# A change to a kernel

A Trainium2 kernel in raw Bass. Each change is traced through the code before it is run; then its result is given, and at the end why.

## The inputs

From the reference program:

~~~python
D_MODEL = 1024
BATCH = 1
SEQ = 128
DEPTH = 2
DEC_BATCH = 1
DEC_SEQ = 256
PAST_LEN = 128
GRID_W = 64
A_WIDTH = D_MODEL // 4
B_WIDTH = D_MODEL // 4
C_WIDTH = D_MODEL // 2
MIX_WIDTH = A_WIDTH + B_WIDTH + C_WIDTH
N_HEADS_ATTN = 8
HEAD_DIM = C_WIDTH // N_HEADS_ATTN
POOL_WINDOWS = (2, 4, 8, 16)
N_POOL_GROUPS = 4
POOL_GROUP_C = B_WIDTH // N_POOL_GROUPS
NA_ROWS_MAX = 8
NA_COLS = 16
NA_QB = NA_COLS
NA_KB = 2 * NA_COLS
PEER_HEADS = 8
PEER_KEYS = 128
PEER_EXPERTS = PEER_KEYS * PEER_KEYS
PEER_TOPK = 16
PEER_QDIM = 256
PEER_HALF = PEER_QDIM // 2
PEER_CHUNK = 128
IN_COLS = 3 * A_WIDTH + B_WIDTH + 3 * C_WIDTH
IN_SPLITS = [A_WIDTH, 2 * A_WIDTH, 3 * A_WIDTH, 3 * A_WIDTH + B_WIDTH,
             3 * A_WIDTH + B_WIDTH + C_WIDTH, 3 * A_WIDTH + B_WIDTH + 2 * C_WIDTH]
N_MOD = 6
EPS = 1e-6
NEG_INF = -1e30
kernel_name = 'hybrid_conv_pool_natten_peer_diffusion_step'
_drawn_inputs = setup_inputs
def setup_inputs(seed: int = 0) -> dict:
    key = jax.random.key(seed)
    ks = jax.random.split(key, 21)
    nrm = jax.random.normal
    f32 = jnp.float32
    D = D_MODEL
    return {
        'x_prompt': nrm(ks[0], (BATCH, SEQ, D), f32),
        'x_sample': nrm(ks[1], (DEC_BATCH, DEC_SEQ, D), f32),
        'c': nrm(ks[2], (DEC_BATCH, D), f32),
        'cache_k': nrm(ks[3], (DEC_BATCH, DEPTH, N_HEADS_ATTN, PAST_LEN, HEAD_DIM), f32),
        'cache_v': nrm(ks[4], (DEC_BATCH, DEPTH, N_HEADS_ATTN, PAST_LEN, HEAD_DIM), f32),
        'c_ctx': nrm(ks[5], (D,), f32),
        'norm1_g': 1.0 + 0.1 * nrm(ks[6], (DEPTH, D), f32),
        'norm2_g': 1.0 + 0.1 * nrm(ks[7], (DEPTH, D), f32),
        'w_ada': nrm(ks[8], (DEPTH, D, N_MOD * D), f32) * (0.5 * D ** -0.5),
        'b_ada': 0.02 * nrm(ks[9], (DEPTH, N_MOD * D), f32),
        'w_in': nrm(ks[10], (DEPTH, D, IN_COLS), f32) * D ** -0.5,
        'conv_w': nrm(ks[11], (DEPTH, 3, A_WIDTH), f32) * 3 ** -0.5,
        'pool_w': nrm(ks[12], (DEPTH, N_POOL_GROUPS, POOL_GROUP_C, POOL_GROUP_C), f32) * POOL_GROUP_C ** -0.5,
        'pool_scale': 1.0 + 0.1 * nrm(ks[13], (DEPTH, B_WIDTH), f32),
        'rpb': 0.1 * nrm(ks[14], (DEPTH, N_HEADS_ATTN, 2 * NA_ROWS_MAX - 1, 2 * NA_COLS - 1), f32),
        'w_out': nrm(ks[15], (DEPTH, MIX_WIDTH, D), f32) * MIX_WIDTH ** -0.5,
        'peer_wq': nrm(ks[16], (DEPTH, D, PEER_HEADS * PEER_QDIM), f32) * D ** -0.5,
        'peer_subkeys': nrm(ks[17], (DEPTH, PEER_HEADS, 2, PEER_KEYS, PEER_HALF), f32) * PEER_HALF ** -0.5,
        'peer_u': nrm(ks[18], (DEPTH, PEER_EXPERTS, D), f32) * D ** -0.5,
        'peer_v': nrm(ks[19], (DEPTH, PEER_EXPERTS, D), f32) * 0.5,
        'final_g': 1.0 + 0.1 * nrm(ks[20], (D,), f32),
    }
def setup_inputs(seed=0):
    import zlib
    import numpy as np
    out = dict(_drawn_inputs(seed))
    spreads = {}
    factors = {'rpb': 7.575}
    for name, (base, spread) in spreads.items():
        noise = np.random.default_rng([zlib.crc32(name.encode()), seed]).standard_normal(out[name].shape)
        drawn = base * np.exp(spread * noise) if base else spread * noise
        out[name] = __import__('jax').numpy.asarray(drawn.astype(out[name].dtype))
    for name, factor in factors.items():
        out[name] = (out[name] * factor).astype(out[name].dtype)
    return out
~~~

## The kernel

This version passes the check below. Parts that the changes do not touch are left out, as marked.

~~~python
from contextlib import ExitStack
import numpy as np
import concourse.bass as bass
from concourse import mybir
F32 = mybir.dt.float32
F32R = mybir.dt.float32r
U32 = mybir.dt.uint32
BF16 = mybir.dt.bfloat16
ALU = mybir.AluOpType
ACT = mybir.ActivationFunctionType
AX = mybir.AxisListType
P = 128
D = 1024
KC = D // P
DEPTH = 2
TCTX, TLAT = 128, 256
T = TCTX + TLAT
TB = T // P
SEGS = ((0, TCTX), (TCTX, T))
EPS = 1e-6
WCOLS = 256
AW = D // 4
CW = D // 2
NH, HD = 8, 64
SCALE = HD ** -0.5
# ... lines 26 to 29 left out
PAD = 8
PW = T + 4 * PAD
SEG_AT = (PAD, TCTX + 3 * PAD)
# ... lines 33 to 35 left out
G = 4
NG = NB // G
NEG = -3.0e38
ROW_ADA, ROW_G1, ROW_G2, ROW_PS, ROW_CONV, ROW_FG, NROWS = 0, 48, 56, 64, 66, 72, 80
SH1, SC1, GT1, SH2, SC2, GT2 = (KC * i for i in range(6))
C_ID, C_ONE, C_IOTA, C_RCNT = 0, 128, 256, 384
NCONST = C_RCNT + 2 * T
# ... lines 43 to 51 stand in the diff
WR = 4
AR = 4
U_PER = NB // 2
V_PER = 2 * NG
SP_OUT0, SP_WQ0 = 2 * N_IN, 2 * (N_IN + N_OUT)
# ... lines 57 to 64 stand in the diff
PIECES = 8
GATE_PIECES = {0: (0, 1, 2), 1: (3, 4, 5), 2: (6, 7)}
TAIL_PIECES = {2: (3,), 3: (4,)}
ROUTE_STEPS = 16
BASE = 16512
class Signal:
    def __init__(self, nc, ctx, name, per, credit=0):
        self.sem = ctx.enter_context(nc.semaphore(name))
        self.per, self.credit = per, credit
    def at(self, l, k):
        return l * self.per + (self.credit + k)
class Chain:
    def __init__(self, eng, sig, base, per):
        self.eng, self.sem, self.base, self.per, self.n = eng, sig.sem, base, per, 0
    def then(self, ins, passed=None):
        self.n += 1
        ins.then_inc(self.sem, 1)
        self.eng.wait_ge(self.sem, self.base + self.n)
        if passed is not None:
            self.eng.sem_inc(passed.sem, 1)
    def close(self):
        assert self.n == self.per, (self.n, self.per)
def build(nc, x_t, c_t, c_rows, vecs_t, w_ada, w_mod, w_in, w_out, w_q, subkeys_t, u_t, v_t, bias_t, pool_t, ck_t, cv_t, consts,
          y_t, k_t, v_n):
    ctx = ExitStack()
    place = [BASE]
    def at(name, shape, dtype=F32, offset=None):
        size = (2 if dtype == BF16 else 4) * int(np.prod(shape[1:]))
        if offset is None:
            offset = place[0]
            place[0] += -(-size // 32) * 32
        assert offset + size <= nc.sbuf_usable_end, (name, offset + size)
        return nc.alloc_sbuf_tensor_at(name, list(shape), dtype, offset=offset)
# ... lines 98 to 102 left out
    vecs = at("vecs", [P, NROWS])
# ... lines 104 to 111 left out
    h_hi = at("h_hi", [P, KC, T], F32R)
    h_lo = at("h_lo", [P, KC, T], F32R)
    u_hi = at("u_hi", [P, 2, KC, P], F32R)
    u_lo = at("u_lo", [P, 2, KC, P], F32R)
    arena = place[0]
    branch = at("branch", [P, 6, T])
    pool_in = at("pool_in", [P, 2, PW])
    pool_s = at("pool_s", [P, 2, PW])
    pool_r = at("pool_r", [P, 2, PW])
    pool_d = at("pool_d", [P, 2, T])
    conv_u = at("conv_u", [P, 2, T])
    qT = at("qT", [P, 4, T])
    kT = at("kT", [P, 4, T])
    vN = at("vN", [P, TB, CW])
# ... lines 126 to 131 stand in the diff
    mod_raw = at("mod_raw", [P, 8 * P])
# ... lines 133 to 138 stand in the diff
    s_sb = at("s_sb", [P, HP, NK])
    s_all = at("s_all", [P, TB - 1, HP, NK])
# ... lines 141 to 155 left out
    place[0] = hidden_end
# ... lines 157 to 167 left out
    ps = ctx.enter_context(nc.psum_tensor([P, 8, 512], F32))
# ... lines 169 to 171 left out
    ones = cst[:, C_ONE:C_ONE + P]
    iota = cst[:, C_IOTA:C_IOTA + P]
    def S(name, per, credit=0):
        return Signal(nc, ctx, name, per, credit)
# ... lines 176 to 181 left out
    vec_rdy = S("vec_rdy", 1)
    w_ld = [S(f"w_ld{i}", 16 * FILLS) for i in range(WR)]
    mix_ld = S("mix_ld", 16)
    w_used = S("w_used", W_PER[0])
    sq_rdy = S("sq_rdy", 2 * KC)
# ... lines 187 to 193 left out
    ada_evac = S("ada_evac", 2)
    ada_tr = S("ada_tr", 2)
    mods_rdy = S("mods_rdy", 2)
    mods_ch = S("mods_ch", 2)
    sh_rdy = S("sh_rdy", 3 * 4)
# ... lines 199 to 206 stand in the diff
    pad_rdy = S("pad_rdy", 1)
    poolw_ld = S("poolw_ld", 16)
# ... lines 209 to 216 stand in the diff
    nmax_rdy = S("nmax_rdy", NU)
    exp_rdy = S("exp_rdy", NU, credit=3)
    pr_rdy = S("pr_rdy", NU)
    t_mm = S("t_mm", NU)
    t_evac = S("t_evac", NU, credit=2)
    o_mm = S("o_mm", NU)
    o_evac = S("o_evac", NU, credit=1)
    xo_mm = S("xo_mm", KC)
    xo_evac = S("xo_evac", KC, credit=2)
# ... lines 226 to 251 left out
    NV = 2 * NB
# ... lines 253 to 271 left out
    block = ctx.enter_context(nc.Block())
    def seg_cols(v):
        return slice(SEGS[v][0], SEGS[v][1])
    def ada_tile(slot):
# ... lines 276 to 282 stand in the diff
    def split_source(l, M):
        return wring[:, split_tile(l, M) % WR, :, (M % 2) * P:(M % 2 + 1) * P]
    def mods_wait(eng, l, which):
        if l == 0:
            eng.wait_ge(mods_rdy.sem, which + 1)
# ... lines 288 to 308 left out
    def _(sp):
        for sig in g_st:
            sp.sem_inc(sig.sem, sig.credit)
        for sig in act_st:
            sp.sem_inc(sig.sem, sig.credit)
        sp.dma_start(cst[:], consts[:, 0:C_RCNT]).then_inc(const_ld.sem, 16)
        sp.dma_start(c_in[:], c_t).then_inc(c_ld.sem, 16)
        sp.dma_start(vec_all[:], vecs_t).then_inc(vec_ld.sem, 16)
# ... lines 317 to 328 stand in the diff
                if n < WR:
                    sp.wait_ge(vlo_rdy.sem, vlo_rdy.at(l, G * (n + 1 - WR)))
                else:
                    sp.wait_ge(w_used.sem, w_used.at(l, n + 1 - WR))
# ... lines 333 to 339 left out
            for n in range(WR):
                sp.wait_ge(w_used.sem, w_used.at(l, W_PER[l] + n + 1 - WR))
# ... lines 342 to 416 left out
        for pair in range(4):
# ... lines 418 to 422 left out
    def _(pool):
        nc.gpsimd.memset(silu_c[:], 0.0).then_inc(zero_rdy.sem, 1)
        def next_modulation():
# ... lines 426 to 451 left out
            pool.sem_inc(next_mods_rdy.sem, 1)
        for l in range(DEPTH):
            pool.wait_ge(xa_evac.sem, xa_evac.at(l, 0))
            pool.sem_inc(pool_passed.sem, 1)
            pool.dma_start(rcnt[:].rearrange("p b t -> p (b t)"), consts[:, C_RCNT:]).then_inc(mix_ld.sem, 16)
            nc.gpsimd.memset(pool_in[:], 0.0).then_inc(pad_rdy.sem, 1)
            pool.dma_start(pool_blk[:], pool_t[l]).then_inc(poolw_ld.sem, 16)
# ... lines 459 to 465 stand in the diff
            pool.wait_ge(kv_st.sem, kv_st.at(l, 32))
            pool.sem_inc(pool_passed.sem, 1)
            if l == 0:
                next_modulation()
    @block.tensor
    def _(pe):
        for sig in (gq_mm, h_mm, v_mm):
            pe.sem_inc(sig.sem, sig.credit)
# ... lines 474 to 480 stand in the diff
        for l in range(DEPTH):
            pe.wait_ge(silu_rdy.sem, 1)
# ... lines 483 to 486 left out
            def modulation(n, t, banks):
                tile_in(n)
                w = ada_tile(n % WR)
                cols, half = divmod(t, 2)
                out = slice((cols % 4) * P, (cols % 4 + 1) * P)
                for k in range(KC // 2):
                    for j in range(4):
                        last = nc.tensor.matmul(ps[32 * j:32 * j + 32, banks[cols // 4], out],
                                                silu_c[:, half * (KC // 2) + k], w[:, k, j * P:(j + 1) * P],
                                                start=(half == 0 and k == 0),
                                                stop=(half == 1 and k == KC // 2 - 1))
                last.then_inc(w_used.sem, 1)
            def modulation_turned(part_, banks):
                pe.wait_ge(ada_evac.sem, ada_evac.at(l, part_ + 1))
                for i, bank in enumerate(banks):
                    for k in range(4):
                        at_ = (4 * i + k) * P
                        last = nc.tensor.transpose(ps[:, bank, k * P:(k + 1) * P], mod_raw[:, at_:at_ + P], ident)
                last.then_inc(ada_tr.sem, 1)
            if l == 0:
                for n in range(N_ADA1):
                    modulation(n, n, (6,))
# ... lines 509 to 535 stand in the diff
                    for k in range(KC):
# ... lines 537 to 554 stand in the diff
                q = qT[rows, head // 2, q_cols]
                pe.wait_ge(exp_rdy.sem, exp_rdy.at(l, n - 2))
                bank = s_bank(n)
                if b == 0:
                    nc.tensor.matmul(ps[:, bank, 0:P], q, kT[rows, head // 2, 0:TCTX], start=True, stop=True) \
# ... lines 560 to 566 left out
            scores(0)
            scores(1)
# ... lines 569 to 578 stand in the diff
                    pe.wait_ge(t_evac.sem, t_evac.at(l, n - 1))
                    for k in range(blocks):
                        last = nc.tensor.transpose(ps[:, 2 + n % 2, k * P:(k + 1) * P],
                                                   pr[:, n % 3, k * P:(k + 1) * P], ident)
                    last.then_inc(t_mm.sem, 1)
                if n >= 1:
                    m = n - 1
                    head, b, blocks, _ = unit(m)
                    pair = slice((head // 2) * P, (head // 2 + 1) * P)
                    values = [vN[:, 0, pair]] if b == 0 else [vN[:, 1, pair], vN[:, 2, pair], cV[:, pair]]
                    pe.wait_ge(t_evac.sem, t_evac.at(l, m + 1))
                    pe.wait_ge(o_evac.sem, o_evac.at(l, m))
# ... lines 591 to 594 left out
            pe.wait_ge(o_evac.sem, o_evac.at(l, NU))
            column_blocks(SP_OUT0, KC, xo_mm, xo_evac, 1,
                          after=lambda m: sums(2 * l + 1, [m - 2] if m >= 2 else []))
# ... lines 598 to 600 left out
            def route_scores(tb):
                for n in range(4):
# ... lines 603 to 610 left out
                    if tb == TB - 1 and n % 2:
                        pe.wait_ge(sc_mm.sem, sc_mm.at(l, 4 * tb + n + 1))
                        pe.sem_inc(w_used.sem, 1)
# ... lines 614 to 646 left out
            def unit_step(i, n, last_units):
# ... lines 648 to 650 left out
                pe.wait_ge(vlo_rdy.sem, M + (1 + vlo_rdy.credit))
# ... lines 652 to 655 left out
                for tb in range(TB):
                    cols = slice(tb * P, (tb + 1) * P)
# ... lines 658 to 664 left out
            pe.sem_inc(pe_passed.sem, 1)
# ... lines 666 to 675 left out
        sums(2 * DEPTH, range(KC))
    @block.scalar
# ... lines 678 to 693 stand in the diff
            nc.scalar.copy(u_hi[:, M % 2], split_source(l, M)).then_inc(ch_rdy.sem, 1)
        def norm(N, l, which):
            if which is not None:
                mods_wait(act, l, which)
            for pair in range(4):
                k = 2 * pair
                act.wait_ge(xn_rdy.sem, N * 4 + (pair + 1))
                if which is None:
                    last = nc.scalar.activation(h[:, k], h[:, k], ACT.Copy, scale=vecs[:, ROW_FG + k:ROW_FG + k + 1])
                else:
                    shift = (SH1, SH2)[which]
                    for v in range(2):
                        last = nc.scalar.activation(h[:, k, seg_cols(v)], h[:, k, seg_cols(v)], ACT.Identity,
                                                    scale=gs[l][:, which, k, v:v + 1],
                                                    bias=mods[l][:, shift + k, v:v + 1])
                last.then_inc(h_rdy.sem, 1)
                if which is not None:
                    act.wait_ge(h_rdy.sem, N * 4 + (pair + 1))
                    act.wait_ge(hv_rdy.sem, N * 4 + (pair + 1))
# ... lines 713 to 717 left out
        for l in range(DEPTH):
# ... lines 719 to 721 left out
            nc.scalar.copy(vecs[:], vec_all[:, l]).then_inc(vec_rdy.sem, 1)
            root(2 * l)
            if l == 0:
                act.wait_ge(w_used.sem, w_used.at(l, N_ADA1))
                nc.scalar.copy(mod_raw[:, 0:4 * P], ps[:, 6]).then_inc(ada_evac.sem, 1)
# ... lines 727 to 775 stand in the diff
                    act.wait_ge(t_mm.sem, t_mm.at(l, m + 1))
                    if m >= 2:
                        act.wait_ge(o_mm.sem, o_mm.at(l, m - 1))
                    nc.scalar.copy(prT[:, m % 2].rearrange("p k q -> p (k q)")[:, 0:cols],
                                   ps[:, 2 + m % 2, 0:cols]).then_inc(t_evac.sem, 1)
                if n >= 2:
                    m = n - 2
                    head, _, _, q_cols = unit(m)
                    rows = slice((head % 2) * HD, (head % 2 + 1) * HD)
# ... lines 785 to 797 stand in the diff
            for m in range(HP):
                act.wait_ge(pq_mm.sem, pq_mm.at(l, m + 1))
                nc.scalar.copy(pq[:, m], ps[:, m % 2, 0:T]).then_inc(pq_evac.sem, 1)
                if m < HP - 2:
                    columns_high(l, SP_WQ0 + 2 + m)
            for tb in range(TB):
                to = s_sb if tb == 0 else s_all[:, tb - 1]
# ... lines 805 to 808 left out
            def hidden_step(jb, s, split=True, gelu=True):
                J = l * NB + (jb * 8 + s)
                if gelu:
                    p = (s - 1) % AR
                    act.wait_ge(h_mm.sem, J + h_mm.credit)
# ... lines 814 to 816 left out
                if split:
# ... lines 818 to 820 left out
                    act.wait_ge(h_mm.sem, J + h_mm.credit)
# ... lines 822 to 825 left out
            def last_gelu(jb):
                act.wait_ge(h_mm.sem, l * NB + (jb * 8 + h_mm.credit))
                act.wait_ge(act_st[AR - 1].sem, act_st[AR - 1].at(l, 0) + (jb * (8 // AR) - 1) * 16)
                nc.scalar.activation(act_h[:, AR - 1], ps[:, 7, 0:T], ACT.Gelu_apprx_tanh).then_inc(gelu_rdy.sem, 1)
# ... lines 830 to 886 left out
    def _(dve):
        for sig in (xo_evac, vlo_rdy, xa_evac):
            dve.sem_inc(sig.sem, sig.credit)
        V = nc.vector
        def norm(N, which, before=None):
# ... lines 892 to 932 left out
        for l in range(DEPTH):
            def modulation(which, banks, scale, gain):
                dve.wait_ge(ada_tr.sem, ada_tr.at(l, which + 1))
                dve.wait_ge(vec_rdy.sem, vec_rdy.at(l, 1))
                ch = Chain(dve, mods_ch, mods_ch.at(l, which), 1)
                for i, bank in enumerate(banks):
                    rows = slice(16 * (which + i), 16 * (which + i + 1))
                    last = V.tensor_tensor(mods[0][:, rows], ps[:, bank].rearrange("p (j v) -> p j v", v=32)[:, :, 0:2],
                                           vecs[:, rows].unsqueeze(2).to_broadcast([P, 16, 2]), ALU.add)
                ch.then(last)
                ch.close()
                V.scalar_tensor_tensor(gs[0][:, which], mods[0][:, scale:scale + KC], 1.0,
                                       vecs[:, gain:gain + KC].unsqueeze(2).to_broadcast([P, KC, 2]),
# ... lines 946 to 953 stand in the diff
                V.tensor_tensor(u_lo[:, M % 2], split_source(l, M), u_hi[:, M % 2].bitcast(F32), ALU.subtract) \
                    .then_inc(cl_rdy.sem, 1)
            def ahead():
                if l == 0:
                    modulation(0, (6,), SC1, ROW_G1)
                columns_low(0)
                columns_low(1)
# ... lines 961 to 1018 stand in the diff
                    head, b, _, _ = unit(n)
                    keys = P if b == 0 else KEYS
                    dve.wait_ge(s_mm.sem, s_mm.at(l, n + 1))
# ... lines 1022 to 1037 stand in the diff
                    dve.wait_ge(exp_rdy.sem, exp_rdy.at(l, m + 1))
# ... lines 1039 to 1045 stand in the diff
                add_gated(l, GT1, k % 2, k, xo_evac)
                columns_low(SP_OUT0 + 2 + k)
            norm(2 * l + 1, 1)
            for pair in range(4):
# ... lines 1050 to 1061 left out
            with dve.Fori(0, TB) as tb:
# ... lines 1063 to 1066 left out
                dve.sem_inc(dve_passed.sem, 1)
# ... lines 1068 to 1268 left out
def column_tiles(w, n):
    return w.reshape(DEPTH, KC, P, -1, n).transpose(0, 3, 2, 1, 4).reshape(DEPTH, -1, P, KC * n)
def laid_out(x_prompt, x_sample, c, cache_k, cache_v, c_ctx, norm1_g, norm2_g, w_ada, b_ada, w_in, conv_w, pool_w,
             pool_scale, rpb, w_out, peer_wq, peer_subkeys, peer_u, peer_v, final_g):
    x_t = np.concatenate([x_prompt[0], x_sample[0]]).T.reshape(KC, P, T).transpose(1, 0, 2)
    c_t = np.stack([c_ctx, c[0]]).reshape(2, KC, P).transpose(2, 0, 1)
    rows = [np.concatenate([b_ada[l], norm1_g[l], norm2_g[l], pool_scale[l], conv_w[l].reshape(-1), final_g])
            for l in range(DEPTH)]
    vecs_t = np.stack(rows).reshape(DEPTH, NROWS, P).transpose(2, 0, 1)
    ada = w_ada[0].reshape(2, KC // 2, P, 12, 512).transpose(3, 0, 2, 1, 4).reshape(24, P, -1)
    mod = w_ada[1].reshape(D, N_MOD, 2, P).transpose(1, 3, 2, 0).reshape(N_MOD, P, -1)
    c_rows = np.stack([c_ctx, c[0]]).reshape(1, 2 * D)
# ... lines 1281 to 1284 left out
    for g in range(4):
        half = slice((g % 2) * 64, (g % 2) * 64 + 64)
# ... lines 1287 to 1293 stand in the diff
OUTS = [("y_t", (P, KC, T)), ("k_t", (DEPTH, P, 4, TCTX)), ("v_n", (DEPTH, TCTX, CW))]
def kernel(**inputs):
# ... lines 1296 to 1315 left out
~~~

## The check

Each version is built for the chip and then run in the instruction-level simulator with its race detector on. The run must end, and the outputs must be finite and agree with the reference within bounds. A version can fail by a data race, a semaphore race, a deadlock, NaN or inf, wrong values, a read of memory that it has not written, or a refusal by the build. The simulator fills memory that was never written with NaN and refuses most reads of bytes that still belong to an earlier tile.

## Change 1, to the kernel above

~~~diff
--- before.py
+++ after.py
@@ -43,9 +43,17 @@
 N_ADA1, N_ADA2, N_IN, N_OUT, N_WQ = 8, 16, 10, 4, 8
 N_MOD = 24
 MOD_UNIT = 32
-W_IN0 = (N_ADA1, 0)
-W_ADA2 = (W_IN0[0] + N_IN, None)
-W_OUT0 = (W_ADA2[0] + N_ADA2, N_IN)
+IN_TILES = (4, 5, 6, 7, 8, 9, 3, 0, 2, 1)
+FILL = (6, 7, 0, 1, 4, 5, 2, 3)
+N_QK, N_V = 8, 2 * TB
+N_FIRST = N_QK + N_V
+SP_FILL = N_QK + 4
+ADA_BEHIND = (3, 3, 3, 3, 2, 2, 0, 0, 0, 0)
+W_IN = (tuple(N_ADA1 + i + sum(ADA_BEHIND[:i]) for i in range(N_IN)), tuple(range(N_IN)))
+W_ADA2 = tuple(W_IN[0][i] + 1 + a for i in range(N_IN) for a in range(ADA_BEHIND[i]))
+ADA_AFTER = {1: (0, 1, 2), 3: (3, 4, 5), 5: (6, 7, 8), 7: (9, 10, 11), 8: (12,), 9: (13,), 11: (14,), 12: (15,)}
+PAIRS = ((0, 1, 2, 3), (2, 1, 0, 3), (0, 1, 2, 3))
+W_OUT0 = (N_ADA1 + N_IN + N_ADA2, N_IN)
 W_WQ0 = tuple(n + N_OUT for n in W_OUT0)
 W_SK0 = tuple(n + N_WQ for n in W_WQ0)
 W_PER = tuple(n + 2 for n in W_SK0)
@@ -57,8 +65,6 @@
 N_SPLIT = SP_WQ0 + 2 * N_WQ
 assert all(n % WR == 0 for n in W_PER) and U_PER % WR == 0 and V_PER % WR == 0
 FILLS = (W_PER[0] + U_PER + V_PER) // WR
-ADA_TURN = 18
-OUT_AHEAD = 21
 TOPK_STEPS, GATE_STEPS = 24, 16
 TB_TURNS = (TOPK_STEPS + GATE_STEPS) // 8
 EXP_STEP = 16
@@ -126,6 +132,7 @@
     y = at("y", [P, KC, T])
     cV = at("cV", [P, CW])
     cKT = at("cKT", [P, 4, P])
+    bias_at = place[0]
     bias = at("bias", [P, 2, NH, TLAT])
     norm_t = at("norm_t", [P, 3, T])
     pool_blk = at("pool_blk", [P, 2, P])
@@ -133,6 +140,9 @@
     pr = at("pr", [P, 3, KEYS])
     prT = at("prT", [P, 2, 3, P])
     rcnt = at("rcnt", [P, 2, T])
+    y_lo = at("y_lo", [P, KC, T], F32R)
+    y_hi = at("y_hi", [P, KC, T], F32R, offset=BASE + 4 * C_RCNT + 4 * KC * T)
+    sq = at("sq", [P, KC, T], offset=bias_at)
     place[0] = arena
     act_h = at("act_h", [P, AR, T])
     hidden_end = place[0]
@@ -199,8 +209,8 @@
     sl_rdy = S("sl_rdy", 3 * 4)
     ch_rdy = S("ch_rdy", N_SPLIT)
     cl_rdy = S("cl_rdy", N_SPLIT)
-    pj_mm = S("pj_mm", 22)
-    pj_evac = S("pj_evac", 22, credit=2)
+    pj_mm = S("pj_mm", N_FIRST + KC)
+    pj_evac = S("pj_evac", N_FIRST + KC, credit=2)
     kv_st = S("kv_st", 32)
     cache_ld = S("cache_ld", 32)
     bias_ld = S("bias_ld", 16)
@@ -209,8 +219,9 @@
     conv_ch = S("conv_ch", 4)
     pool_ch = S("pool_ch", 6)
     pd_rdy = S("pd_rdy", 1)
-    pool_mm = S("pool_mm", 1)
-    branch_rdy = S("branch_rdy", 1)
+    pool_mm = S("pool_mm", 2)
+    pool_evac = S("pool_evac", 2)
+    branch_rdy = S("branch_rdy", 2)
     NU = 3 * NH
     s_mm = S("s_mm", NU)
     att_ch = S("att_ch", 2 * NU)
@@ -276,7 +287,7 @@
         return wring[:, slot].rearrange("p k n -> p (k n)").rearrange("p (k n) -> p k n", k=KC // 2)
     def split_tile(l, M):
         if M < SP_OUT0:
-            return W_IN0[l] + M // 2
+            return W_IN[l][M // 2]
         if M < SP_WQ0:
             return W_OUT0[l] + (M - SP_OUT0) // 2
         return W_WQ0[l] + (M - SP_WQ0) // 2
@@ -317,12 +328,16 @@
         sp.dma_start(x[:], x_t).then_inc(x_ld.sem, 16)
         for l in range(DEPTH):
             for n in range(W_PER[l]):
-                for first, count, ada in ((0, N_ADA1, 0), (W_ADA2[0], N_ADA2, N_ADA1)):
-                    if l == 0 and first <= n < first + count:
-                        tile = w_ada[n - first + ada]
-                for first, count, src in ((W_IN0[l], N_IN, w_in), (W_OUT0[l], N_OUT, w_out), (W_WQ0[l], N_WQ, w_q)):
-                    if first <= n < first + count:
-                        tile = src[l, n - first]
+                if l == 0 and n < N_ADA1:
+                    tile = w_ada[n]
+                elif l == 0 and n in W_ADA2:
+                    tile = w_ada[N_ADA1 + W_ADA2.index(n)]
+                elif n in W_IN[l]:
+                    tile = w_in[l, W_IN[l].index(n)]
+                elif n < W_WQ0[l]:
+                    tile = w_out[l, n - W_OUT0[l]]
+                elif n < W_SK0[l]:
+                    tile = w_q[l, n - W_WQ0[l]]
                 dst = wring[:, n % WR].rearrange("p k n -> p (k n)")
                 if n >= W_SK0[l]:
                     tile, dst = subkeys_t[l, n - W_SK0[l]], dst[:, 0:8 * P]
@@ -459,7 +474,7 @@
             pool.dma_start(bias[:].rearrange("p a h k -> p (a h k)"), bias_t[l]).then_inc(bias_ld.sem, 16)
             pool.dma_start(cKT[:].rearrange("p k m -> p (k m)"), ck_t[l]).then_inc(cache_ld.sem, 16)
             pool.dma_start(cV[:], cv_t[l]).then_inc(cache_ld.sem, 16)
-            pool.wait_ge(pj_evac.sem, pj_evac.at(l, 22))
+            pool.wait_ge(pj_evac.sem, pj_evac.at(l, N_FIRST))
             pool.sem_inc(pool_passed.sem, 1)
             pool.dma_start(v_n[l], vN[:, 0]).then_inc(kv_st.sem, 16)
             pool.dma_start(k_t[l], kT[:, :, 0:TCTX]).then_inc(kv_st.sem, 16)
@@ -474,7 +489,7 @@
         def sums(N, blocks):
             for k in blocks:
                 pe.wait_ge(sq_rdy.sem, N * KC + (k + 1))
-                last = nc.tensor.matmul(ps[:, 5, 0:T], ones, h[:, k], start=(k == 0), stop=(k == KC - 1))
+                last = nc.tensor.matmul(ps[:, 5, 0:T], ones, (sq if N % 2 else h)[:, k], start=(k == 0), stop=(k == KC - 1))
                 if k == KC - 1:
                     last.then_inc(sum_mm.sem, 1)
         pe.wait_ge(const_ld.sem, 16)
@@ -509,27 +524,34 @@
                 modulation_turned(0, (6,))
             def columns_split(M):
                 pe.wait_ge(cl_rdy.sem, cl_rdy.at(l, M + 1))
-                if M % 2:
+                if M % 2 and not (l == 0 and M < SP_FILL):
                     pe.sem_inc(w_used.sem, 1)
             def column_blocks(first, count, mm, evac, moving, after=None):
+                order = [2 * pair + b for pair in PAIRS[moving] for b in range(2)]
                 for m in range(count):
                     columns_split(first + m)
                     pe.wait_ge(evac.sem, evac.at(l, m - 1))
-                    for k in range(KC):
-                        if m == 0 and k % 2 == 0:
-                            pe.wait_ge(sl_rdy.sem, sl_rdy.at(l, 4 * moving + k // 2 + 1))
-                        for n, (w, hx) in enumerate(((u_hi, h_lo), (u_hi, h_hi), (u_lo, h_hi))):
+                    for i, k in enumerate(order):
+                        if m == 0 and i % 2 == 0:
+                            pe.wait_ge(sl_rdy.sem, sl_rdy.at(l, 4 * moving + i // 2 + 1))
+                        m_hi, m_lo = (y_hi, y_lo) if moving == 1 else (h_hi, h_lo)
+                        for n, (w, hx) in enumerate(((u_hi, m_lo), (u_hi, m_hi), (u_lo, m_hi))):
                             last = nc.tensor.matmul(ps[:, m % 2, 0:T], w[:, m % 2, k], hx[:, k],
-                                                    start=(k == 0 and n == 0), stop=(k == KC - 1 and n == 2))
+                                                    start=(i == 0 and n == 0), stop=(i == KC - 1 and n == 2))
+                            if i == n == 0 and m % 2 and l == 0 and moving == 0:
+                                last.then_inc(w_used.sem, 1)
                     last.then_inc(mm.sem, 1)
                     if after is not None:
                         after(m)
-            column_blocks(0, 16, pj_mm, pj_evac, 0)
+            def ada_after(block):
+                for t in ADA_AFTER.get(block, ()) if l == 0 else ():
+                    modulation(W_ADA2[t], t, (4, 7))
+            column_blocks(0, N_QK, pj_mm, pj_evac, 0, after=ada_after)
             for n in range(2):
-                columns_split(16 + 2 * n)
-                columns_split(17 + 2 * n)
+                columns_split(N_QK + 2 * n)
+                columns_split(N_QK + 1 + 2 * n)
                 for tb in range(TB):
-                    m = 16 + n * TB + tb
+                    m = N_QK + n * TB + tb
                     cols = slice(tb * P, (tb + 1) * P)
                     out = ps[:, m % 2, 0:WCOLS].rearrange("p (b n) -> p b n", b=2)
                     pe.wait_ge(pj_evac.sem, pj_evac.at(l, m - 1))
@@ -537,18 +559,32 @@
                         for i, (hx, w) in enumerate(((h_lo, u_hi), (h_hi, u_hi), (h_hi, u_lo))):
                             last = nc.tensor.matmul(out, hx[:, k, cols], w[:, :, k],
                                                     start=(k == 0 and i == 0), stop=(k == KC - 1 and i == 2))
+                            if k == i == tb == 0 and l == 0:
+                                last.then_inc(w_used.sem, 1)
                     last.then_inc(pj_mm.sem, 1)
+                    ada_after(m)
             if l == 0:
                 pe.wait_ge(mods_rdy.sem, 1)
             pe.wait_ge(poolw_ld.sem, poolw_ld.at(l, 16))
-            pe.wait_ge(vec_rdy.sem, vec_rdy.at(l, 1))
-            pe.wait_ge(pd_rdy.sem, pd_rdy.at(l, 1))
-            for b, bank in enumerate((4, 7)):
-                last = nc.tensor.matmul(ps[:, bank, 0:T], pool_blk[:, b], pool_d[:, b], start=True, stop=True)
-            last.then_inc(pool_mm.sem, 1)
-            pe.wait_ge(pj_evac.sem, pj_evac.at(l, 22))
+            pe.wait_ge(pj_evac.sem, pj_evac.at(l, N_FIRST))
             pe.wait_ge(cache_ld.sem, cache_ld.at(l, 32))
-            pe.wait_ge(branch_rdy.sem, branch_rdy.at(l, 1))
+            def fill(j, third):
+                if third == 0:
+                    columns_split(SP_FILL + j)
+                    pe.wait_ge(pj_evac.sem, pj_evac.at(l, N_FIRST + j - 1))
+                    if j >= 6:
+                        pe.wait_ge(pool_evac.sem, pool_evac.at(l, j - 5))
+                for k in ((0, 1, 2), (3, 4, 5), (6, 7))[third]:
+                    for n, (w, hx) in enumerate(((u_hi, h_lo), (u_hi, h_hi), (u_lo, h_hi))):
+                        last = nc.tensor.matmul(ps[:, (4, 7)[j % 2], 0:T], w[:, j % 2, k], hx[:, k],
+                                                start=(k == 0 and n == 0), stop=(k == KC - 1 and n == 2))
+                if third == 2:
+                    last.then_inc(pj_mm.sem, 1)
+            def pool_mix(b):
+                pe.wait_ge(pd_rdy.sem, pd_rdy.at(l, 1))
+                pe.wait_ge(pj_evac.sem, pj_evac.at(l, N_FIRST + 5 + b))
+                nc.tensor.matmul(ps[:, (4, 7)[b], 0:T], pool_blk[:, b], pool_d[:, b], start=True, stop=True) \
+                    .then_inc(pool_mm.sem, 1)
             def scores(n):
                 head, b, _, q_cols = unit(n)
                 rows = slice((head % 2) * HD, (head % 2 + 1) * HD)
@@ -569,10 +605,14 @@
             for n in range(NU + 1):
                 if n + 2 < NU:
                     scores(n + 2)
-                if l == 0 and n < N_ADA2:
-                    modulation(W_ADA2[0] + n, n, (4, 7))
-                if l == 0 and n == ADA_TURN:
+                if l == 0 and n == 0:
                     modulation_turned(1, (4, 7))
+                if l == 0 and n == 1:
+                    pe.wait_ge(mods_rdy.sem, 2)
+                if n >= 1:
+                    fill(*divmod(n - 1, 3))
+                if n in (17, 20):
+                    pool_mix((17, 20).index(n))
                 if n < NU:
                     head, b, blocks, _ = unit(n)
                     pe.wait_ge(pr_rdy.sem, pr_rdy.at(l, n + 1))
@@ -678,16 +718,16 @@
     def _(act):
         for sig in (pj_evac, exp_rdy, t_evac, o_evac, pq_evac, s_next, gq_evac, gelu_rdy):
             act.sem_inc(sig.sem, sig.credit)
-        def squares(x_in, l, rise, blocks=range(KC)):
+        def squares(x_in, l, rise, blocks=range(KC), out=h):
             for k in blocks:
                 act.wait_ge(x_in.sem, x_in.at(l, rise + k + 1))
-                nc.scalar.activation(h[:, k], x[:, k], ACT.Square).then_inc(sq_rdy.sem, 1)
+                nc.scalar.activation(out[:, k], x[:, k], ACT.Square).then_inc(sq_rdy.sem, 1)
         def root(N):
             act.wait_ge(var_rdy.sem, N + 1)
             nc.scalar.activation(norm_t[:, 1], norm_t[:, 0], ACT.Sqrt).then_inc(std_rdy.sem, 1)
         def high(l, i, src, pair):
             blocks = slice(2 * pair, 2 * pair + 2)
-            nc.scalar.copy(h_hi[:, blocks], src[:, blocks]).then_inc(sh_rdy.sem, 1)
+            nc.scalar.copy((y_hi if i == 1 else h_hi)[:, blocks], src[:, blocks]).then_inc(sh_rdy.sem, 1)
         def columns_high(l, M):
             n = split_tile(l, M)
             act.wait_ge(w_ld[n % WR].sem, w_ld[n % WR].at(l, 16 * (n // WR + 1)))
@@ -727,49 +767,47 @@
             columns_high(l, 0)
             columns_high(l, 1)
             norm(2 * l, l, 0)
-            for m in range(22):
+            for m in range(N_FIRST):
                 act.wait_ge(pj_mm.sem, pj_mm.at(l, m + 1))
                 src = ps[:, m % 2, 0:T]
+                if m < 4:
+                    last = nc.scalar.activation(qT[:, m], src, ACT.Copy, scale=SCALE)
+                elif m < N_QK:
+                    last = nc.scalar.copy(kT[:, m - 4], src)
+                else:
+                    n, tb = divmod(m - N_QK, TB)
+                    last = nc.scalar.copy(vN[:, tb, n * WCOLS:(n + 1) * WCOLS], ps[:, m % 2, 0:WCOLS])
+                last.then_inc(pj_evac.sem, 1)
+                if m < N_QK:
+                    columns_high(l, m + 2)
+                if m in (N_QK + TB - 1, N_FIRST - 1):
+                    M = SP_FILL - 2 if m < N_FIRST - 1 else SP_FILL
+                    columns_high(l, M)
+                    columns_high(l, M + 1)
+            def fill_evac(j):
+                act.wait_ge(pj_mm.sem, pj_mm.at(l, N_FIRST + j + 1))
+                m, src = FILL[j], ps[:, (4, 7)[j % 2], 0:T]
                 if m < 6:
                     last = nc.scalar.copy(branch[:, m], src)
-                elif m < 8:
+                else:
                     if m == 6:
                         act.wait_ge(pad_rdy.sem, pad_rdy.at(l, 1))
                     for v in range(2):
                         w = SEGS[v][1] - SEGS[v][0]
                         last = nc.scalar.copy(pool_in[:, m - 6, SEG_AT[v]:SEG_AT[v] + w], src[:, seg_cols(v)])
-                elif m < 12:
-                    last = nc.scalar.activation(qT[:, m - 8], src, ACT.Copy, scale=SCALE)
-                elif m < 16:
-                    last = nc.scalar.copy(kT[:, m - 12], src)
-                else:
-                    n, tb = divmod(m - 16, TB)
-                    last = nc.scalar.copy(vN[:, tb, n * WCOLS:(n + 1) * WCOLS], ps[:, m % 2, 0:WCOLS])
                 last.then_inc(pj_evac.sem, 1)
-                if m < 16:
-                    columns_high(l, m + 2)
-                if m == 18:
-                    columns_high(l, 18)
-                    columns_high(l, 19)
+            if l == 0:
+                act.wait_ge(w_used.sem, w_used.at(l, W_ADA2[-1] + 1))
+                for i, bank in enumerate((4, 7)):
+                    last = nc.scalar.copy(mod_raw[:, i * 4 * P:(i + 1) * 4 * P], ps[:, bank])
+                last.then_inc(ada_evac.sem, 1)
             for n in range(NU + 2):
-                if n == 0:
-                    act.wait_ge(branch_rdy.sem, branch_rdy.at(l, 1))
-                    high(l, 1, y, 0)
-                    high(l, 1, y, 1)
-                if n == OUT_AHEAD:
-                    columns_high(l, SP_OUT0)
-                    columns_high(l, SP_OUT0 + 1)
                 if n < NU:
                     keys = P if unit(n)[1] == 0 else KEYS
                     act.wait_ge(nmax_rdy.sem, nmax_rdy.at(l, n + 1))
                     nc.scalar.activation(pr[:, n % 3, 0:keys], ps[:, s_bank(n), 0:keys], ACT.Exp,
                                          bias=stat[:, n % 3, 1:2], accum_out=stat[:, n % 3, 2:3]) \
                         .then_inc(exp_rdy.sem, 1)
-                if l == 0 and n == ADA_TURN:
-                    act.wait_ge(w_used.sem, w_used.at(l, W_ADA2[0] + N_ADA2))
-                    for i, bank in enumerate((4, 7)):
-                        last = nc.scalar.copy(mod_raw[:, i * 4 * P:(i + 1) * 4 * P], ps[:, bank])
-                    last.then_inc(ada_evac.sem, 1)
                 if 1 <= n <= NU:
                     m = n - 1
                     cols = unit(m)[2] * P
@@ -785,13 +823,27 @@
                     act.wait_ge(o_mm.sem, o_mm.at(l, m + 1))
                     nc.scalar.copy(y[rows, 4 + head // 2, q_cols], ps[rows, 5, 0:P]) \
                         .then_inc(o_evac.sem, 1)
-                if n in (NU // 2 + 1, NU + 1):
+                if n >= 3 and n % 3 == 0:
+                    fill_evac(n // 3 - 1)
+                if n >= 5 and n % 3 == 2 and n // 3 <= 6:
+                    columns_high(l, SP_FILL + 1 + n // 3)
+                if n == NU // 2 + 1:
                     act.wait_ge(o_evac.sem, o_evac.at(l, n - 1))
-                    high(l, 1, y, 2 if n < NU else 3)
+                    high(l, 1, y, 2)
+                if n == NU - 2:
+                    columns_high(l, SP_OUT0)
+                    act.wait_ge(branch_rdy.sem, branch_rdy.at(l, 1))
+                    high(l, 1, y, 1)
+                if n == NU + 1:
+                    columns_high(l, SP_OUT0 + 1)
+                    act.wait_ge(branch_rdy.sem, branch_rdy.at(l, 2))
+                    high(l, 1, y, 0)
+                    act.wait_ge(o_evac.sem, o_evac.at(l, NU))
+                    high(l, 1, y, 3)
             for m in range(KC):
                 act.wait_ge(xo_mm.sem, xo_mm.at(l, m + 1))
                 columns_high(l, SP_OUT0 + 2 + m)
-                squares(xo_evac, l, 0, (m,))
+                squares(xo_evac, l, 0, (m,), out=sq)
             root(2 * l + 1)
             norm(2 * l + 1, l, 1)
             act.wait_ge(kv_st.sem, kv_st.at(l, 32))
@@ -946,8 +998,9 @@
                                        ALU.add, ALU.mult).then_inc(mods_rdy.sem, 1)
             def low(i, src, pair):
                 blocks = slice(2 * pair, 2 * pair + 2)
-                dve.wait_ge(sh_rdy.sem, sh_rdy.at(l, 4 * i + pair + 1))
-                V.tensor_tensor(h_lo[:, blocks], src[:, blocks], h_hi[:, blocks].bitcast(F32), ALU.subtract) \
+                dve.wait_ge(sh_rdy.sem, sh_rdy.at(l, 4 * i + PAIRS[i].index(pair) + 1))
+                hi, lo = (y_hi, y_lo) if i == 1 else (h_hi, h_lo)
+                V.tensor_tensor(lo[:, blocks], src[:, blocks], hi[:, blocks].bitcast(F32), ALU.subtract) \
                     .then_inc(sl_rdy.sem, 1)
             def columns_low(M):
                 dve.wait_ge(ch_rdy.sem, ch_rdy.at(l, M + 1))
@@ -961,58 +1014,68 @@
             norm(2 * l, 0, before=ahead)
             for pair in range(4):
                 low(0, h, pair)
-            for M in range(2, 10):
+            for M in range(2, SP_FILL + 2):
                 columns_low(M)
-            dve.wait_ge(pj_evac.sem, pj_evac.at(l, 6))
-            ch = Chain(dve, conv_ch, conv_ch.at(l, 0), 4)
-            ch.then(V.tensor_tensor(conv_u[:], branch[:, 4:6], branch[:, 0:2], ALU.mult))
-            columns_low(10)
             def tap(w, b):
                 return vecs[:, ROW_CONV + 2 * w + b:ROW_CONV + 2 * w + b + 1]
-            for b in range(2):
-                last = V.tensor_scalar(y[:, b], conv_u[:, b], tap(1, b), None, ALU.mult)
-            ch.then(last)
-            columns_low(11)
-            for w, to, of in ((0, 1, 0), (2, 0, 1)):
-                for b in range(2):
-                    for lo, hi in SEGS:
-                        n = hi - lo - 1
-                        out = y[:, b, lo + to:lo + to + n]
-                        last = V.scalar_tensor_tensor(out, conv_u[:, b, lo + of:lo + of + n], tap(w, b), out,
-                                                      ALU.mult, ALU.add)
-                ch.then(last)
-                columns_low(12 if w == 0 else 13)
-            ch.close()
-            V.tensor_tensor(y[:, 0:2], y[:, 0:2], branch[:, 2:4], ALU.mult)
-            dve.wait_ge(pj_evac.sem, pj_evac.at(l, 8))
-            ch = Chain(dve, pool_ch, pool_ch.at(l, 0), 6)
-            ch.then(V.tensor_tensor(pool_s[:, :, 1:PW], pool_in[:, :, 0:PW - 1], pool_in[:, :, 1:PW], ALU.add))
-            columns_low(14)
-            ch.then(V.tensor_tensor(pool_r[:, :, 2:PW - 1], pool_s[:, :, 1:PW - 2], pool_s[:, :, 3:PW], ALU.add))
-            columns_low(15)
-            ch.then(V.tensor_tensor(pool_s[:, 1, 4:PW - 3], pool_r[:, 1, 2:PW - 5], pool_r[:, 1, 6:PW - 1], ALU.add))
-            ch.then(V.tensor_tensor(pool_r[64:P, 1, 8:PW - 7], pool_s[64:P, 1, 4:PW - 11], pool_s[64:P, 1, 12:PW - 3],
-                                    ALU.add))
-            columns_low(16)
-            ch.then(V.tensor_copy(pool_s[64:P, :, PAD:PW - PAD], pool_r[64:P, :, PAD:PW - PAD]))
-            dve.wait_ge(mix_ld.sem, mix_ld.at(l, 16))
-            for v, (lo, hi) in enumerate(SEGS):
-                cols = slice(SEG_AT[v], SEG_AT[v] + hi - lo)
-                last = V.tensor_tensor(pool_d[:, :, lo:hi], pool_s[:, :, cols], rcnt[:, :, lo:hi], ALU.mult)
-            ch.then(last)
-            ch.close()
-            columns_low(17)
-            for v, (lo, hi) in enumerate(SEGS):
-                cols = slice(SEG_AT[v], SEG_AT[v] + hi - lo)
-                last = V.tensor_tensor(pool_d[:, :, lo:hi], pool_d[:, :, lo:hi], pool_in[:, :, cols], ALU.subtract)
-            last.then_inc(pd_rdy.sem, 1)
-            columns_low(18)
-            columns_low(19)
-            dve.wait_ge(pool_mm.sem, pool_mm.at(l, 1))
-            for b, bank in enumerate((4, 7)):
-                last = V.tensor_scalar(y[:, 2 + b], ps[:, bank, 0:T], vecs[:, ROW_PS + b:ROW_PS + b + 1], None,
-                                       ALU.mult)
-            last.then_inc(branch_rdy.sem, 1)
+            pool_c = Chain(dve, pool_ch, pool_ch.at(l, 0), 6)
+            conv_c = Chain(dve, conv_ch, conv_ch.at(l, 0), 4)
+            def branch_step(n):
+                if n == 7:
+                    dve.wait_ge(pj_evac.sem, pj_evac.at(l, N_FIRST + 2))
+                    pool_c.then(V.tensor_tensor(pool_s[:, :, 1:PW], pool_in[:, :, 0:PW - 1], pool_in[:, :, 1:PW],
+                                                ALU.add))
+                if n == 8:
+                    pool_c.then(V.tensor_tensor(pool_r[:, :, 2:PW - 1], pool_s[:, :, 1:PW - 2], pool_s[:, :, 3:PW],
+                                                ALU.add))
+                if n == 10:
+                    pool_c.then(V.tensor_tensor(pool_s[:, 1, 4:PW - 3], pool_r[:, 1, 2:PW - 5], pool_r[:, 1, 6:PW - 1],
+                                                ALU.add))
+                    pool_c.then(V.tensor_tensor(pool_r[64:P, 1, 8:PW - 7], pool_s[64:P, 1, 4:PW - 11],
+                                                pool_s[64:P, 1, 12:PW - 3], ALU.add))
+                if n == 11:
+                    pool_c.then(V.tensor_copy(pool_s[64:P, :, PAD:PW - PAD], pool_r[64:P, :, PAD:PW - PAD]))
+                    dve.wait_ge(mix_ld.sem, mix_ld.at(l, 16))
+                    for v, (lo, hi) in enumerate(SEGS):
+                        cols = slice(SEG_AT[v], SEG_AT[v] + hi - lo)
+                        last = V.tensor_tensor(pool_d[:, :, lo:hi], pool_s[:, :, cols], rcnt[:, :, lo:hi], ALU.mult)
+                    pool_c.then(last)
+                    pool_c.close()
+                if n == 13:
+                    for v, (lo, hi) in enumerate(SEGS):
+                        cols = slice(SEG_AT[v], SEG_AT[v] + hi - lo)
+                        last = V.tensor_tensor(pool_d[:, :, lo:hi], pool_d[:, :, lo:hi], pool_in[:, :, cols],
+                                               ALU.subtract)
+                    last.then_inc(pd_rdy.sem, 1)
+                if n in (17, 20):
+                    b = (17, 20).index(n)
+                    dve.wait_ge(pool_mm.sem, pool_mm.at(l, b + 1))
+                    last = V.tensor_scalar(y[:, 2 + b], ps[:, (4, 7)[b], 0:T], vecs[:, ROW_PS + b:ROW_PS + b + 1], None,
+                                           ALU.mult)
+                    last.then_inc(pool_evac.sem, 1)
+                    if b == 1:
+                        dve.wait_ge(pool_evac.sem, pool_evac.at(l, 2))
+                        dve.sem_inc(branch_rdy.sem, 1)
+                if n == 19:
+                    dve.wait_ge(pj_evac.sem, pj_evac.at(l, N_FIRST + 6))
+                    conv_c.then(V.tensor_tensor(conv_u[:], branch[:, 4:6], branch[:, 0:2], ALU.mult))
+                if n == 21:
+                    for b in range(2):
+                        last = V.tensor_scalar(y[:, b], conv_u[:, b], tap(1, b), None, ALU.mult)
+                    conv_c.then(last)
+                if n in (22, 23):
+                    w, to, of = ((0, 1, 0), (2, 0, 1))[n - 22]
+                    for b in range(2):
+                        for lo, hi in SEGS:
+                            size = hi - lo - 1
+                            out = y[:, b, lo + to:lo + to + size]
+                            last = V.scalar_tensor_tensor(out, conv_u[:, b, lo + of:lo + of + size], tap(w, b), out,
+                                                          ALU.mult, ALU.add)
+                    conv_c.then(last)
+                if n == 24:
+                    conv_c.close()
+                    dve.wait_ge(pj_evac.sem, pj_evac.at(l, N_FIRST + KC))
+                    V.tensor_tensor(y[:, 0:2], y[:, 0:2], branch[:, 2:4], ALU.mult).then_inc(branch_rdy.sem, 1)
             ch = Chain(dve, att_ch, att_ch.at(l, 0), 2 * NU)
             for n in range(NU + 1):
                 if n < NU:
@@ -1022,16 +1085,8 @@
                     ch.then(V.reduce_max(stat[:, n % 3, 0:1], ps[:, s_bank(n), 0:keys], AX.X))
                     V.tensor_scalar(stat[:, n % 3, 1:2], stat[:, n % 3, 0:1], -1.0, None, ALU.mult) \
                         .then_inc(nmax_rdy.sem, 1)
-                if l == 0 and n == ADA_TURN + 2:
+                if l == 0 and n == 0:
                     modulation(1, (4, 7), SC2, ROW_G2)
-                if n == 2:
-                    low(1, y, 0)
-                    low(1, y, 1)
-                if n == NU // 2 + 2:
-                    low(1, y, 2)
-                if n == OUT_AHEAD:
-                    columns_low(SP_OUT0)
-                    columns_low(SP_OUT0 + 1)
                 if n >= 1:
                     m = n - 1
                     keys = P if unit(m)[1] == 0 else KEYS
@@ -1039,7 +1094,18 @@
                     ch.then(V.reciprocal(stat[:, m % 3, 3:4], stat[:, m % 3, 2:3]))
                     V.tensor_scalar(pr[:, m % 3, 0:keys], pr[:, m % 3, 0:keys], stat[:, m % 3, 3:4], None,
                                     ALU.mult).then_inc(pr_rdy.sem, 1)
+                branch_step(n)
+                if n >= 6 and n % 3 == 0 and n <= 21:
+                    columns_low(SP_FILL + n // 3)
+                if n == NU // 2 + 2:
+                    low(1, y, 2)
+                if n == NU - 2:
+                    columns_low(SP_OUT0)
+                if n == NU - 1:
+                    low(1, y, 1)
             ch.close()
+            columns_low(SP_OUT0 + 1)
+            low(1, y, 0)
             low(1, y, 3)
             for k in range(KC):
                 dve.wait_ge(xo_mm.sem, xo_mm.at(l, k + 1))
@@ -1287,7 +1353,7 @@
         pool_t[:, half, g // 2, half] = pool_w[:, g]
     ck_t = cache_k[0].transpose(0, 1, 3, 2).reshape(DEPTH, 4, P, P).transpose(0, 2, 1, 3).reshape(DEPTH, P, CW)
     cv_t = cache_v[0].transpose(0, 2, 1, 3).reshape(DEPTH, P, CW)
-    return [x_t, c_t, c_rows, vecs_t, ada, mod, column_tiles(w_in, WCOLS), column_tiles(w_out, WCOLS),
+    return [x_t, c_t, c_rows, vecs_t, ada, mod, column_tiles(w_in, WCOLS)[:, list(IN_TILES)], column_tiles(w_out, WCOLS),
             column_tiles(peer_wq, WCOLS), sk, u_t, v_t, bias_layout(rpb), pool_t, ck_t, cv_t, constants()]
 NAMES = ["x_t", "c_t", "c_rows", "vecs_t", "w_ada", "w_mod", "w_in", "w_out", "w_q", "subkeys_t", "u_t", "v_t", "bias_t", "pool_t",
          "ck_t", "cv_t", "consts"]
~~~

### Trace

1. Hunks in order.
 - Constants: `IN_TILES`, `FILL`, `ADA_BEHIND`, `W_IN`, `W_ADA2` as tuples, `ADA_AFTER`, `PAIRS`, `SP_FILL` = 12, `N_FIRST` = 14. `ADA_TURN` and `OUT_AHEAD` go.
 - Buffers: `y_lo` is new in the arena, `y_hi` sits at a fixed offset, `sq` sits over `bias`.
 - Semaphores: `pj_*` stay at 14 + 8 = 22. `pool_mm` and `branch_rdy` become 2, `pool_evac` is new.
 - SP: the tile choice. Pool: `kv_st` stores wait for 14 evacuations.
 - PE: `sums` reads `sq` for odd N. `w_used` rises on matmuls in layer 0. Modulation moves between blocks. `fill` and `pool_mix` use banks 4 and 7.
 - ACT: new evacuation order, `fill_evac`, early turn copy, `y_hi`.
 - DVE: `branch_step`, new `low` and `columns_low` places. Host: `w_in` is permuted.

2. Ring indices. `W_IN[0]` is 8, 12, 16, 20, 24, 27, 30, 31, 32, 33. `W_ADA2` is 9-11, 13-15, 17-19, 21-23, 25, 26, 28, 29. Together they cover 8..33 once, and `W_OUT0[0]` = 34. The SP chain then gives w_out 34..37, w_q 38..45 and subkeys 46, 47.

3. Does PE release tiles in that order? Block 1 raises for tile 8 at its first matmul, then modulations 0-2 release 9-11. Block 3 gives 12, then 13-15. Block 5 gives 16, then 17-19. Block 7 gives 20, then 21-23. V block 8 gives 24, then 25. After block 9 comes 26. Block 11 gives 27, then 28. After block 12 comes 29. The order matches. Each tile-8-like release follows `cl_rdy` ≥ M+1 for the odd M, so ACT and DVE have both read the slot.

4. Can a sequencer `sem_inc` overtake a matmul increment? The Trainium skill's PSUM page says a sequencer instruction does not wait for engine completion. In layer 0 the first `sem_inc` is M=13, at n=4. By then PE has passed `pe.wait_ge(mods_rdy.sem, 2)` at n=1, and that needs ACT's wait for `w_used` 30. All thirty engine increments have therefore landed.

5. Can ACT stall the ring? At m=0 it calls `columns_high(l, 2)`, tile 12, which needs `w_used` 9. PE block 1 gives that from `cl_rdy` 2 and credit alone. At m=6 it needs tile 24, so `w_used` 21; block 7 needs the evacuations of blocks 0..5 and `cl_rdy` 8, all earlier. At m=10, M=10 and 11 need tile 27, `w_used` 24, reached after block 7. At m=13, M=12 and 13 need tile 30, `w_used` 27, reached after block 9. No cycle appears.

6. Is `u_hi` overwritten too soon? M=8 follows block 6, M=9 follows block 7. M=10 and 11 follow `pj_mm` 11, the last user of M=8 and 9. M=12 and 13 follow `pj_mm` 14. M=14 comes at ACT n=5, after `fill_evac(0)` at n=3. M=19 comes at n=20, after fill 5 at n=18. M=20 comes at n=22, after fill 6 at n=21. M=21 comes at n=25, after fill 7 at n=24. DVE's `u_lo` writes inherit this through `ch_rdy`.

7. Which weights does each block get? The permuted tiles 4,5 | 6,7 | 8,9 are q, k, v. Then 3, 0, 2, 1 hold blocks (6,7), (0,1), (4,5), (2,3), exactly `FILL`.

8. Banks 4 and 7. Modulation writes them during the projection in banks 0 and 1. ACT copies them after `w_used` 30, PE turns them at n=0 after `ada_evac` 2, and DVE reads them at n=0 and chains before `mods_rdy`. Fill 0 begins at n=1 behind `mods_rdy` 2. Each modulation accumulation is complete before the next `start` in its bank and quadrant, so cleared bits harm nothing.

9. Later turns. Fill j runs at n = 3j+1..3j+3 and waits for fill j-2's evacuation. `pool_mix(0)` at n=17 takes bank 4 after five fill evacuations; fill 5 is then open in bank 7. `pool_mix(1)` at n=20 takes bank 7 after six; fill 6 is open in bank 4. Fill 6 at n=19 waits `pool_evac` 1, and fill 7 at n=22 waits 2. No open sum is cleared, and no reader shares the bank.

10. Attention hang? First: DVE n=6 needs `ch_rdy` 15 from ACT n=5, and PE n=7 needs that `cl_rdy`. Middle: DVE n=17 posts `pr_rdy` 17 before waiting `pool_mm` 1. PE reaches n=17 with that value or less and needs `pd_rdy` from n=13 and ACT n=15. Last: DVE n=24 posts `pr_rdy` 24 and then waits for fill 7's evacuation. PE n=23 proceeds, n=24 fills, ACT n=24 evacuates. DVE n=22 waits for ACT n=22, whose own wait, `branch_rdy` 1, came at DVE n=20.

11. Branch data. `pool_in` is read at n=7 after fills 0 and 1. The pool chain makes 1+1+2+2 = 6 steps, then the subtraction at n=13. Convolution reads blocks 0, 1, 4, 5 at n=19 after fills 0..5, and makes 4 steps at 19, 21, 22, 23. The product at n=24 waits for blocks 2 and 3. Each same-engine dependence among these steps passes a chain wait.

12. Split order. ACT's `high` goes 2, 1, 0, 3 (n=13, 22, 25, 25), and so does DVE's `low`. `PAIRS[1].index(pair)` and PE's `order` agree. Pair 0 waits `branch_rdy` 2, pair 1 waits 1, pair 3 waits for all `o_evac`.

13. Aliases. `sq` takes 12288 bytes of `bias`'s 16384. Its first write follows `xo_mm` and `xo_evac`, after all bias use. Layer 1's bias load waits for `xa_evac`. `y_hi` starts at 16512+1536+12288 = 30336, which is `h` if constants, x and h come first; those lines are left out. With `h`, its readers (`high(l, 0, h, ...)`, `low(0, h, ...)`, `sums`) finish before `pj_mm` 1, and `norm(2l+1)` rewrites it only after the last of `sums`, which follows the last output matmul. Odd-N `sums` read `sq`, so `y_hi` is not disturbed by squares. `h_hi` stays intact through the fills.

14. Space. The arena now sums to 109312 bytes: 97024 plus 12288. The visible tensors before it (constants, x, h, vecs, split pairs, a 32768-byte ring presumed) reach about 116672, leaving roughly 3392 of 229376 for small unseen tensors, if that is the usable end. The total cannot be formed. The same holds for where `next_modulation` keeps its data relative to `y_lo`, as those lines are left out.

15. Operand legality. `y_hi` and `y_lo` are F32R like `h_hi`, and are written by ACT copy and DVE subtract. `sq` is F32 like `h`. GPSIMD gains no PSUM operand.

16. Weighing. No printed line shows a fault. The riskiest new access is `y_hi` over the bytes of `h`, closed by the `pj_mm` waits before the first `high(l, 1, y, 2)` and by `xo_mm` before the next norm. Remaining doubt is the tight arena growth and the unseen layout. The forecast is a pass.

Verdict before the run: it passes the check (chance of passing: 77 in 100).

### Result

The version passed the check. It also gave the right result on a Trainium2 chip.

## Why change 1 passed

A near version failed with a data race:

~~~text
RaceCondition: Single-core race (core 0)
READ(h_hi_62) without proper synchronization with prior op WRITE(h_hi_62) which is Activation instruction #103, but this READ is only synchronized with Activation instructions through #102.
Prior Instruction I-9793 : ACT TensorCopy wait:S[o_evac]>=13 out=[dt.float32r@h_hi_62_set+1536:[[3072, 128], [1, 768]]] in=[dt.float32@y_75_set+1536:[[3072, 128], [1, 768]]]  update:S[sh_rdy]++1
[cut]
~~~

From that version to this one (the hunks that bear on the fault; one other is left out):

~~~diff
--- before.py
+++ after.py
@@ -133,4 +133,5 @@
     cV = at("cV", [P, CW])
     cKT = at("cKT", [P, 4, P])
+    bias_at = place[0]
     bias = at("bias", [P, 2, NH, TLAT])
     norm_t = at("norm_t", [P, 3, T])
@@ -140,4 +141,7 @@
     prT = at("prT", [P, 2, 3, P])
     rcnt = at("rcnt", [P, 2, T])
+    y_lo = at("y_lo", [P, KC, T], F32R)
+    y_hi = at("y_hi", [P, KC, T], F32R, offset=BASE + 4 * C_RCNT + 4 * KC * T)
+    sq = at("sq", [P, KC, T], offset=bias_at)
     place[0] = arena
     act_h = at("act_h", [P, AR, T])
@@ -486,5 +490,5 @@
             for k in blocks:
                 pe.wait_ge(sq_rdy.sem, N * KC + (k + 1))
-                last = nc.tensor.matmul(ps[:, 5, 0:T], ones, h[:, k], start=(k == 0), stop=(k == KC - 1))
+                last = nc.tensor.matmul(ps[:, 5, 0:T], ones, (sq if N % 2 else h)[:, k], start=(k == 0), stop=(k == KC - 1))
                 if k == KC - 1:
                     last.then_inc(sum_mm.sem, 1)
@@ -531,5 +535,6 @@
                         if m == 0 and i % 2 == 0:
                             pe.wait_ge(sl_rdy.sem, sl_rdy.at(l, 4 * moving + i // 2 + 1))
-                        for n, (w, hx) in enumerate(((u_hi, h_lo), (u_hi, h_hi), (u_lo, h_hi))):
+                        m_hi, m_lo = (y_hi, y_lo) if moving == 1 else (h_hi, h_lo)
+                        for n, (w, hx) in enumerate(((u_hi, m_lo), (u_hi, m_hi), (u_lo, m_hi))):
                             last = nc.tensor.matmul(ps[:, m % 2, 0:T], w[:, m % 2, k], hx[:, k],
                                                     start=(i == 0 and n == 0), stop=(i == KC - 1 and n == 2))
@@ -714,8 +719,8 @@
         for sig in (pj_evac, exp_rdy, t_evac, o_evac, pq_evac, s_next, gq_evac, gelu_rdy):
             act.sem_inc(sig.sem, sig.credit)
-        def squares(x_in, l, rise, blocks=range(KC)):
+        def squares(x_in, l, rise, blocks=range(KC), out=h):
             for k in blocks:
                 act.wait_ge(x_in.sem, x_in.at(l, rise + k + 1))
-                nc.scalar.activation(h[:, k], x[:, k], ACT.Square).then_inc(sq_rdy.sem, 1)
+                nc.scalar.activation(out[:, k], x[:, k], ACT.Square).then_inc(sq_rdy.sem, 1)
         def root(N):
             act.wait_ge(var_rdy.sem, N + 1)
@@ -723,5 +728,5 @@
         def high(l, i, src, pair):
             blocks = slice(2 * pair, 2 * pair + 2)
-            nc.scalar.copy(h_hi[:, blocks], src[:, blocks]).then_inc(sh_rdy.sem, 1)
+            nc.scalar.copy((y_hi if i == 1 else h_hi)[:, blocks], src[:, blocks]).then_inc(sh_rdy.sem, 1)
         def columns_high(l, M):
             n = split_tile(l, M)
@@ -839,5 +844,5 @@
                 act.wait_ge(xo_mm.sem, xo_mm.at(l, m + 1))
                 columns_high(l, SP_OUT0 + 2 + m)
-                squares(xo_evac, l, 0, (m,))
+                squares(xo_evac, l, 0, (m,), out=sq)
             root(2 * l + 1)
             norm(2 * l + 1, l, 1)
@@ -995,5 +1000,6 @@
                 blocks = slice(2 * pair, 2 * pair + 2)
                 dve.wait_ge(sh_rdy.sem, sh_rdy.at(l, 4 * i + PAIRS[i].index(pair) + 1))
-                V.tensor_tensor(h_lo[:, blocks], src[:, blocks], h_hi[:, blocks].bitcast(F32), ALU.subtract) \
+                hi, lo = (y_hi, y_lo) if i == 1 else (h_hi, h_lo)
+                V.tensor_tensor(lo[:, blocks], src[:, blocks], hi[:, blocks].bitcast(F32), ALU.subtract) \
                     .then_inc(sl_rdy.sem, 1)
             def columns_low(M):
~~~

The riskiest place is the overlap of `fill` with the early `high(l, 1, y, 2)`. Eight fill blocks run at PE steps 1 to 24 and read `h_hi` and `h_lo` for every k. ACT already splits y's pair 2 at n=13, where `o_evac.at(0, 12)` is 13.

In the near version that copy wrote `h_hi`. Its message names the write: `wait:S[o_evac]>=13`, element offset 1536 = 4*384, length 768, so blocks 4 and 5 of `h_hi`. It does not name the reader. Likely it is a fill matmul: `fill(4, 1)` at n=14 reads k = 3, 4, 5, and fills 5 to 7 read those blocks later. No PE wait in fill 4 covers that copy. Fills 5 to 7 do follow it, because their `cl_rdy` waits need `columns_high` calls that ACT makes from n=14 on, but they would then read y's data where h is needed, so a wait alone is no cure.

Here `(y_hi if i == 1 else h_hi)` and `(y_hi, y_lo) if moving == 1` give y its own pair, so the fill operands stay whole. `y_hi` is placed by a fixed offset, apparently over `h`, so squares during the output matmuls go to `sq`, over `bias`, and odd-N `sums` read `sq`. The deciding rule comes from code and message: an operand still to be read may not be overwritten, and a read needs an ordering with the last write.

The trace in hindsight. Step 13 decided it: "`h_hi` stays intact through the fills", with `sq` and the odd-N `sums` keeping squares off `y_hi`. That sentence is short for the central risk; it does not set copy n=13 beside fills 4 to 7, though steps 9 and 12 hold the numbers. Recounts agree: 97024 + 12288 = 109312, 116672 + 109312 = 225984, and 3392 below 229376. Step 13's placement of `h` and step 14's total rest on left-out lines. The build's acceptance settles that the space suffices, and the simulator pass settles that no harmful overlap was met there; the right result on the chip is a separate observation.

To carry over. When matmuls over an old operand are spread through a later phase, list the last read of each block of its split buffers and check every early write of the next operand's split against it; if the new split is moved over another buffer, check that buffer's writers too.
